# A change to a kernel

A Trainium2 kernel in Tile. Each change is traced through the code before it is run; then its result is given, and at the end why.

## The inputs

From the reference program:

~~~python
D_MODEL = 1024
BATCH = 1
SEQ = 1024
DEPTH = 1
GRID_W = 64
CTX_LEN = 256
HEAD_DIM = 64
NA_HEADS = 8
NA_WIDTH = NA_HEADS * HEAD_DIM
NA_WIN_H = 8
NA_WIN_W = 16
HY_WIDTH = D_MODEL // 2
HY_ORDER = 2
HY_SHORT = 3
HY_EMB = 33
HY_BANDS = (HY_EMB - 1) // 2
HY_FFN = 64
HY_FAST_DECAY = 0.3
HY_SLOW_DECAY = 1.5
HY_TARGET = 1e-2
HY_FILTER_SCALE = 0.008
HY_PROJ = (HY_ORDER + 1) * HY_WIDTH
FFN_HIDDEN = -(-(8 * D_MODEL) // (3 * 256)) * 256
N_MOD = 6
ROPE_THETA = 10000.0
RMS_EPS = 1e-6
NEG_INF = -1e30
IN_SPLITS = (NA_WIDTH, 2 * NA_WIDTH, 3 * NA_WIDTH, 3 * NA_WIDTH + HY_WIDTH,
             3 * NA_WIDTH + 2 * HY_WIDTH, 3 * NA_WIDTH + HY_PROJ, 3 * NA_WIDTH + HY_PROJ + D_MODEL)
IN_WIDTH = 3 * NA_WIDTH + HY_PROJ + 2 * D_MODEL
kernel_name = 'hybrid_na_hyena_dit_block'
_drawn_inputs = setup_inputs
def setup_inputs(seed: int = 0) -> dict:
    key = jax.random.key(seed)
    ks = jax.random.split(key, 32)
    f32 = jnp.float32
    def nrm(k, shape, scale):
        return jax.random.normal(k, shape, f32) * scale
    return {
        'x': nrm(ks[0], (BATCH, SEQ, D_MODEL), 1.0),
        'c': nrm(ks[1], (BATCH, D_MODEL), 1.0),
        'ctx': nrm(ks[2], (BATCH, CTX_LEN, D_MODEL), 1.0),
        'c_ctx': nrm(ks[3], (D_MODEL,), 1.0),
        'w_ada': nrm(ks[4], (DEPTH, D_MODEL, N_MOD * D_MODEL), D_MODEL ** -0.5),
        'b_ada': nrm(ks[5], (DEPTH, N_MOD * D_MODEL), 0.02),
        'norm1_g': 1.0 + nrm(ks[6], (DEPTH, D_MODEL), 0.02),
        'norm2_g': 1.0 + nrm(ks[7], (DEPTH, D_MODEL), 0.02),
        'w_in': nrm(ks[8], (DEPTH, D_MODEL, IN_WIDTH), D_MODEL ** -0.5),
        'na_rpb': nrm(ks[9], (DEPTH, NA_HEADS, 2 * NA_WIN_H - 1, 2 * NA_WIN_W - 1), 0.1),
        'hy_conv_w': nrm(ks[10], (DEPTH, HY_SHORT, HY_PROJ), HY_SHORT ** -0.5),
        'hy_conv_b': nrm(ks[11], (DEPTH, HY_PROJ), 0.02),
        'hy_ffn_w1': nrm(ks[12], (DEPTH, HY_EMB, HY_FFN), HY_EMB ** -0.5),
        'hy_ffn_b1': nrm(ks[13], (DEPTH, HY_FFN), 0.1),
        'hy_ffn_w2': nrm(ks[14], (DEPTH, HY_FFN, HY_FFN), HY_FFN ** -0.5),
        'hy_ffn_b2': nrm(ks[15], (DEPTH, HY_FFN), 0.1),
        'hy_sin_freq': 1.0 + nrm(ks[16], (DEPTH, HY_FFN), 0.05),
        'hy_ffn_w3': nrm(ks[17], (DEPTH, HY_FFN, 2 * HY_ORDER * HY_WIDTH), HY_FILTER_SCALE),
        'hy_bias': nrm(ks[18], (DEPTH, HY_ORDER, HY_WIDTH), 0.2),
        'w_na_o': nrm(ks[19], (DEPTH, NA_WIDTH, D_MODEL), NA_WIDTH ** -0.5),
        'w_hy_o': nrm(ks[20], (DEPTH, HY_WIDTH, D_MODEL), HY_WIDTH ** -0.5),
        'w_out': nrm(ks[21], (DEPTH, D_MODEL, D_MODEL), D_MODEL ** -0.5),
        'ffn_w1': nrm(ks[22], (DEPTH, D_MODEL, FFN_HIDDEN), D_MODEL ** -0.5),
        'ffn_w3': nrm(ks[23], (DEPTH, D_MODEL, FFN_HIDDEN), D_MODEL ** -0.5),
        'ffn_w2': nrm(ks[24], (DEPTH, FFN_HIDDEN, D_MODEL), FFN_HIDDEN ** -0.5),
        'final_g': 1.0 + nrm(ks[25], (D_MODEL,), 0.02),
    }
def setup_inputs(seed=0):
    import zlib
    import numpy as np
    out = dict(_drawn_inputs(seed))
    spreads = {}
    factors = {'norm1_g': 3.081, 'norm2_g': 6.051, 'na_rpb': 8.0, 'final_g': 2.835}
    for name, (base, spread) in spreads.items():
        noise = np.random.default_rng([zlib.crc32(name.encode()), seed]).standard_normal(out[name].shape)
        drawn = base * np.exp(spread * noise) if base else spread * noise
        out[name] = __import__('jax').numpy.asarray(drawn.astype(out[name].dtype))
    for name, factor in factors.items():
        out[name] = (out[name] * factor).astype(out[name].dtype)
    return out
~~~

## The kernel

This version passes the check below. Parts that the changes do not touch are left out, as marked.

~~~python
import math
from contextlib import ExitStack
import numpy as np
import concourse.bass as bass
import concourse.tile as tile
from concourse import mybir
from concourse.masks import make_identity
F32 = mybir.dt.float32
F32R = mybir.dt.float32r
AF = mybir.ActivationFunctionType
ALU = mybir.AluOpType
AX = mybir.AxisListType
PSUM = bass.MemoryType.PSUM
DRAM = bass.MemoryType.DRAM
P = 128
D = 1024
# ... lines 17 to 22 stand in the diff
S2 = math.sqrt(0.5)
RPB_FRONT = 144
RPB_LEN = 784
RPB_LOW = 95
RPB_WIN = 528
CBASE = (0, 8, 24, 32)
COFF = (15, 7, 7, -1)
TWO_PI = 2.0 * math.pi
C1 = 6.28125
C2 = TWO_PI - C1
MAGIC = 12582912.0
PI_LO = float(np.nextafter(np.float32(math.pi), np.float32(0)))
if PI_LO > math.pi:
    PI_LO = float(np.nextafter(np.float32(PI_LO), np.float32(0)))
def _constants():
    f32 = np.float32
# ... lines 39 to 41 left out
    fwd = np.zeros((4, P, 2, 3, P), f32)
    inv = np.zeros((4, P, 2, 3, P), f32)
    for ci, ks in enumerate(CLASSES):
        for j, kk in enumerate(ks):
# ... lines 46 to 49 left out
            fwd[ci, :, j, 0], fwd[ci, :, j, 1], fwd[ci, :, j, 2] = c, s, -s
            inv[ci, :, j, 0], inv[ci, :, j, 1], inv[ci, :, j, 2] = c.T, -s.T, s.T
    out["dft_f"], out["dft_i"] = fwd, inv
    L = T
# ... lines 54 to 59 left out
    out["feat"] = np.ascontiguousarray(np.concatenate([z.T, z[rev].T], 0))
    lo, hi = math.log(1e-2) / 1.5, math.log(1e-2) / 0.3
    deltas = np.abs(np.linspace(lo, hi, 512, dtype=f32))
    dec = np.exp((-t[:, None] * deltas[None, :]).astype(np.float64)).astype(f32) * f32(2.0 ** -10)
    drev = dec[rev].copy()
    drev[0] = 0.0
    both = np.stack([dec, drev], 1).reshape(4, 2, P, 2, 2, 256)
    out["decay"] = np.ascontiguousarray(both.transpose(4, 0, 3, 2, 1, 5)).reshape(2, 4, 2, P, 512)
    tok = np.arange(T)
    rows, cols = (tok // 64).astype(f32), (tok % 64).astype(f32)
    invf = (f32(10000.0) ** (-np.arange(16, dtype=f32) / f32(16))).astype(f32)
    cs, sn = np.zeros((P, T), f32), np.zeros((P, T), f32)
# ... lines 72 to 76 left out
    blk = lambda t: t.reshape(P, 2, 8, 4, 16).transpose(0, 1, 3, 2, 4).reshape(P, T)
# ... lines 78 to 83 left out
    for rb in range(2):
        for r in range(8):
            st = min(max(8 * rb + r - 4, 0), 8) - 4 * rb
            for k in range(12):
                if not st <= k < st + 8:
                    tab[r, 4 * rb:4 * rb + 4, k, :] = NEG
        for cb in range(4):
            for q in range(16):
                st = min(max(16 * cb + q - 8, 0), 48) - CBASE[cb]
                for k in range(32):
                    if not st <= k < st + 16:
# ... lines 95 to 98 left out
def _layout(i):
# ... lines 100 to 104 left out
    out["cc"] = C(np.stack([A("c")[0].reshape(8, P).T, A("c_ctx").reshape(8, P).T], -1))
# ... lines 106 to 108 left out
    out["ng"] = C(np.stack([A("norm1_g")[0].reshape(8, P).T, A("norm2_g")[0].reshape(8, P).T], 1))
# ... lines 110 to 124 left out
    for n, s in (("w_na_o", "wna"), ("w_hy_o", "why")):
        out[s] = C(A(n)[0].reshape(4, P, 8, P).transpose(2, 1, 0, 3)).reshape(8, P, 512)
    out["wout"] = C(A("w_out")[0].reshape(8, P, D))
    for n, s in (("ffn_w1", "w1"), ("ffn_w3", "w3")):
        out[s] = C(A(n)[0].reshape(8, P, NH, P).transpose(2, 1, 0, 3)).reshape(NH, P, D)
    out["w2"] = C(A("ffn_w2")[0].reshape(NH, P, D))
    out["fg"] = C(A("final_g")[None])
    return out
def _merged(*gens):
    live = [[g, n, 0] for g, n in gens]
    while live:
        live.sort(key=lambda e: (e[2] + 0.5) / e[1])
        e = live[0]
        try:
            n = next(e[0])
# ... lines 140 to 147 stand in the diff
class Block:
    def __init__(self, tc, a, out, dump=None):
        self.tc, self.nc, self.a, self.out = tc, tc.nc, a, out
        self.ready = {}
    def split(self, hi, lo, src):
        self.nc.scalar.copy(hi, src)
        self.nc.vector.tensor_sub(lo, src, hi.bitcast(F32))
    def weights(self, pool, src, n=D, tag="w"):
        nc = self.nc
        raw = pool.tile([P, D], F32, tag=tag + "r", name=tag + "r")[:, :n]
        nc.sync.dma_start(raw, src)
        hi = pool.tile([P, D], F32R, tag=tag + "h", name=tag + "h")[:, :n]
        lo = pool.tile([P, D], F32R, tag=tag + "l", name=tag + "l")[:, :n]
        self.split(hi, lo, raw)
        return hi, lo
    def gemm(self, ps, w, x, nk, width=512, pos=0):
        nc = self.nc
        (wh, wl), (xh, xl) = w, x
# ... lines 166 to 172 left out
    def setup(self, pool):
        nc, a = self.nc, self.a
        self.ident = pool.tile([P, P], F32, name="ident")
        make_identity(nc, self.ident)
# ... lines 177 to 193 left out
    def ada_early(self, pool, psf, ps):
        nc = self.nc
        b = pool.tile([P, 512], F32, tag="htmp", name="msb", bufs=3)
        nc.scalar.copy(b[:, 0:256], ps[:, 0:256])
        nc.vector.tensor_copy(b[:, 256:512], ps[:, 256:512])
        pt = psf.tile([P, 512], F32, tag="f", name="ada_t")
        for j in range(4):
            nc.tensor.transpose(pt[:, j * P:(j + 1) * P], b[:, j * P:(j + 1) * P], self.ident)
        v = pt.rearrange("p (k s j w) -> p s w j k", k=4, s=2, j=2)
        cols = lambda t: t.rearrange("p (j k) -> p j k", j=2)
        for w in range(2):
            sh, sc = cols(self.mod1[:, w, 1, :]), cols(self.mod1[:, w, 0, :])
            nc.vector.tensor_tensor(sh, v[:, 0, w], cols(self.bcol[:, 0, :]), op=ALU.add)
            nc.vector.tensor_tensor(sc, v[:, 1, w], cols(self.bcol[:, 1, :]), op=ALU.add)
            nc.vector.scalar_tensor_tensor(sc, sc, 1.0, cols(self.ng[:, 0, :]), op0=ALU.add, op1=ALU.mult)
# ... lines 209 to 215 left out
    def modulated(self, pool, psf, xs, n, mod, hi, lo):
        nc = self.nc
        for k in range(8):
            pt = psf.tile([P, 512], F32, tag="f", name="hT_ps")
            for j in range(n):
                nc.tensor.transpose(pt[:, j * P:(j + 1) * P], xs[j][:, k * P:(k + 1) * P], self.ident)
# ... lines 222 to 229 left out
    def hidden(self, pool, wpool, mp, hid, w3, hT, hcT, psf):
# ... lines 231 to 233 left out
        ps = psf.tile([P, 512], F32, tag="f", name="ada_ps")
        def load(j):
            x = pool.tile([P, D], F32, tag="x", name="x", bufs=10)
            nc.sync.dma_start(x, a["x"][j * P:(j + 1) * P, :] if j < 8 else a["ctx"][(j - 8) * P:(j - 7) * P, :])
            xs.append(x)
# ... lines 239 to 245 left out
        for k in range(8):
# ... lines 247 to 251 left out
            if k == 0:
                self.filter_hidden(mp, hid, psf)
            if 1 <= k < 5:
                load(k - 1)
            if k == 5:
                self.ready[4] = self.weights(wpool, a["w_in"][4])
        normed(0, 4, "rstd1")
        self.ada_early(pool, psf, ps)
        self.ready[5] = self.weights(wpool, a["w_in"][5])
        for j in range(4, 10):
            load(j)
        nc.gpsimd.dma_start(w3, a["fw3"])
        self.modulated(pool, psf, xs[0:4], 4, self.mod1[:, 0], hT[0][:, :, 0:512], hT[1][:, :, 0:512])
        normed(4, 6, "rstd1b")
        self.modulated(pool, psf, xs[4:8], 4, self.mod1[:, 0], hT[0][:, :, 512:T], hT[1][:, :, 512:T])
        self.modulated(pool, psf, xs[8:], 2, self.mod1[:, 1], hcT[0], hcT[1])
    def filter_hidden(self, pool, hid, psf):
# ... lines 269 to 271 left out
        z = pool.tile([66, T], F32, name="feat")
# ... lines 273 to 280 left out
        h1 = pool.tile([P, T], F32, name="fh1")
        for w, src, b, dst in ((w1, z, 0, h1), (w2, h1, 1, hid)):
            arg = pool.tile([P, T], F32, tag="farg", name="farg", bufs=1)
            kf = pool.tile([P, T], F32, tag="fkf", name="fkf", bufs=1)
            for h in range(2):
                sl = slice(h * 512, (h + 1) * 512)
                ps = psf.tile([P, 512], F32, tag="f", name="mlp_ps")
                nc.tensor.matmul(ps, w, src[:, sl], start=True, stop=True)
                nc.vector.tensor_scalar(arg[:, sl], ps, col[:, b:b + 1], col[:, 2:3], op0=ALU.add, op1=ALU.mult)
            nc.vector.tensor_scalar(kf, arg, 1.0 / TWO_PI, MAGIC, op0=ALU.mult, op1=ALU.add)
            nc.vector.tensor_scalar(kf, kf, MAGIC, None, op0=ALU.subtract)
            nc.vector.scalar_tensor_tensor(arg, kf, -C1, arg, op0=ALU.mult, op1=ALU.add)
            nc.vector.scalar_tensor_tensor(arg, kf, -C2, arg, op0=ALU.mult, op1=ALU.add)
            nc.vector.tensor_scalar(arg, arg, PI_LO, -PI_LO, op0=ALU.min, op1=ALU.max)
            nc.scalar.activation(dst, arg, AF.Sin)
    def filters(self, pool, psf, hid, w3):
        nc, a = self.nc, self.a
        for hf in range(2):
# ... lines 299 to 317 stand in the diff
                                               op0=ALU.mult, op1=ALU.add)
                x = pool.tile([P, 4, 2, 256], F32, tag="v8", name="fx")
                nc.vector.tensor_add(x[:, :, 0, :], v[1][:, :, 0, :], v[1][:, :, 1, :])
# ... lines 321 to 334 stand in the diff
        def level2(kappa, w):
            be = math.pi * (2 * kappa + 1) / 8
            t, g = math.tan(be), math.cos(be)
            x = pool.tile([P, 2, 2, 256], F32, tag="t4", name="x2")
            nc.vector.scalar_tensor_tensor(x[:, :, 0, :], w[:, 2:4, 1, :], t, w[:, 2:4, 0, :], op0=ALU.mult, op1=ALU.add)
            nc.vector.scalar_tensor_tensor(x[:, :, 1, :], w[:, 2:4, 0, :], -t, w[:, 2:4, 1, :], op0=ALU.mult, op1=ALU.add)
            fl = lambda u: u.rearrange("p a b c -> p (a b c)")
            for k, sg in ((kappa, g), (kappa + 4, -g)):
# ... lines 343 to 352 stand in the diff
            x = pool.tile([P, 2, 256], F32, tag="t2", name="x3", bufs=2)
            nc.vector.scalar_tensor_tensor(x[:, 0], b[:, 1, 1], t, b[:, 1, 0], op0=ALU.mult, op1=ALU.add)
# ... lines 355 to 366 stand in the diff
        nc.tensor.matmul(ps, m[:, 0], v.rearrange("p a b -> p (a b)"), start=True, stop=False)
# ... lines 368 to 374 stand in the diff
        nc.sync.dma_start(u, self.zd[o][hf])
        wp = pool.tile([P, 4, 2, 256], F32, tag="v8", name="wp")
        wm = pool.tile([P, 4, 2, 256], F32, tag="v8", name="wm")
        nc.vector.scalar_tensor_tensor(wp[:, :, 0, :], u[:, 4:8], S2, u[:, 0:4], op0=ALU.mult, op1=ALU.add)
        nc.scalar.mul(wp[:, :, 1, :], u[:, 4:8], -S2)
        nc.vector.scalar_tensor_tensor(wm[:, :, 0, :], u[:, 4:8], -S2, u[:, 0:4], op0=ALU.mult, op1=ALU.add)
        nc.scalar.mul(wm[:, :, 1, :], u[:, 4:8], S2)
        es = {}
        wk = {}
# ... lines 384 to 390 stand in the diff
                uv = us[j].rearrange("p (a b) -> p a b", a=2)
                t1 = pool.tile([P, 2, 256], F32, tag="t1", name="t1", bufs=1)
                t2 = pool.tile([P, 2, 256], F32, tag="t1b", name="t2", bufs=1)
                nc.vector.tensor_tensor(t1, uv, ks[:, 0:1, :].broadcast_to((P, 2, 256)), op=ALU.mult)
                nc.vector.tensor_tensor(t2, uv, ks[:, 1:2, :].broadcast_to((P, 2, 256)), op=ALU.mult)
# ... lines 396 to 402 stand in the diff
        def combine(ci, pb, bp):
            k = CLASSES[ci][0]
            e = pool.tile([P, 2, 2, 256], F32, tag="b", name="e", bufs=4)
            al = math.pi * (2 * k + 1) / 16
            t = math.tan(al)
            nc.vector.tensor_add(e[:, 0].rearrange("p a b -> p (a b)"), pb, bp)
            d = pool.tile([P, 2, 256], F32, tag="t2", name="d3", bufs=2)
            nc.vector.tensor_sub(d.rearrange("p a b -> p (a b)"), pb, bp)
            nc.vector.scalar_tensor_tensor(e[:, 1, 0], d[:, 1], -t, d[:, 0], op0=ALU.mult, op1=ALU.add)
            nc.vector.scalar_tensor_tensor(e[:, 1, 1], d[:, 0], t, d[:, 1], op0=ALU.mult, op1=ALU.add)
            es[k] = (e, math.cos(al))
            if ci % 2:
                kap = k - 4
                (ea, ca), (eb, cb) = es.pop(kap), es.pop(k)
                w = pool.tile([P, 4, 2, 256], F32, tag="v8", name="wk")
                d = pool.tile([P, 2, 2, 256], F32, tag="t4", name="d2")
                nc.vector.tensor_scalar_mul(ea[:, 1], ea[:, 1], ca)
                nc.vector.tensor_add(w[:, 0], ea[:, 0], eb[:, 0])
                nc.vector.tensor_sub(d[:, 0], ea[:, 0], eb[:, 0])
                nc.vector.scalar_tensor_tensor(w[:, 1], eb[:, 1], cb, ea[:, 1], op0=ALU.mult, op1=ALU.add)
                nc.vector.scalar_tensor_tensor(d[:, 1], eb[:, 1], -cb, ea[:, 1], op0=ALU.mult, op1=ALU.add)
                be = math.pi * (2 * kap + 1) / 8
                t = math.tan(be)
# ... lines 426 to 441 stand in the diff
        y = pool.tile([P, 8, 256], F32, tag="v8", name="yo")
        nc.vector.tensor_scalar_mul(w0[:, 2:4], w0[:, 2:4], c0)
        nc.vector.tensor_add(y[:, 0:2], w0[:, 0:2, 0, :], w2[:, 0:2, 0, :])
        nc.vector.scalar_tensor_tensor(y[:, 2:4], w2[:, 2:4, 0, :], c2, w0[:, 2:4, 0, :], op0=ALU.mult, op1=ALU.add)
        nc.vector.tensor_sub(fl(w0[:, 0:2]), fl(w0[:, 0:2]), fl(w2[:, 0:2]))
        nc.vector.scalar_tensor_tensor(fl(w0[:, 2:4]), fl(w2[:, 2:4]), -c2, fl(w0[:, 2:4]), op0=ALU.mult, op1=ALU.add)
        nc.vector.tensor_sub(y[:, 4:8], w0[:, :, 0, :], w0[:, :, 1, :])
        nc.vector.tensor_tensor(y[:, 0:4], y[:, 0:4], hx[:, 0:4], op=ALU.mult)
# ... lines 450 to 476 stand in the diff
            w = self.ready.pop(f)
            if i + 1 < len(chunks) and chunks[i + 1] not in self.ready:
                with self.tc.high_priority():
                    self.ready[chunks[i + 1]] = self.weights(wpool, self.a["w_in"][chunks[i + 1]])
            st = self.stg.tile([P, T], F32, tag="o", name="proj")
            ps = []
            for h in range(2):
                sl = slice(h * 512, (h + 1) * 512)
                ps.append(psg.tile([P, 512], F32, tag="g", name="in_ps"))
                self.gemm(ps[h], w, hT, 8, 512, h * 512)
                if f < 4:
                    nc.scalar.mul(st[:, sl].rearrange("p (c r i) -> p c r i", c=4, r=8),
                                  ps[h].rearrange("p (r c i) -> p c r i", r=8, c=4), 0.125)
                elif f < 12:
                    nc.scalar.copy(st[:, sl], ps[h])
                elif f < 24:
                    j = f - 12
                    c0, c1, c2, cb = (self.cw[:, j, n:n + 1] for n in range(4))
                    nc.scalar.activation(st[:, sl], ps[h], AF.Identity, bias=cb, scale=c1)
                    def tap(d0, d1, src, c):
                        nc.vector.scalar_tensor_tensor(st[:, d0:d1], src, c, st[:, d0:d1], op0=ALU.mult, op1=ALU.add)
                    if h == 0:
                        tap(1, 512, ps[0][:, 0:511], c0)
                        tap(0, 511, ps[0][:, 1:512], c2)
                    else:
                        tap(512, 513, ps[0][:, 511:512], c0)
                        tap(513, T, ps[1][:, 0:511], c0)
                        tap(511, T - 1, ps[1], c2)
# ... lines 505 to 514 stand in the diff
            elif f < 12:
                turn.append((st, 8, self.vd.rearrange("(n p) c -> p n c", p=P)[:, :, (f - 8) * P:(f - 7) * P]))
            elif f < 24:
                g, cc = j // 4, j % 4
                turn.append((st, 8, (self.zd[0] if g == 0 else self.hxd[g - 1])[cc // 2][:, :, (cc % 2) * P:(cc % 2 + 1) * P]))
            else:
                nc.gpsimd.dma_start(self.gd[f - 24], st)
            if 4 <= f < 12:
                sc = self.stg.tile([P, TC], F32, tag="oc", name="projc", bufs=1)
                nc.scalar.copy(sc, pc[:, 0:TC])
                if f < 8:
                    nc.gpsimd.dma_start(self.kcd[f - 4], sc)
                else:
                    turn.append((sc, 2, self.vcd.rearrange("(n p) c -> p n c", p=P)[:, :, (f - 8) * P:(f - 7) * P]))
            yield
    def attention(self, pool, kpool, prep, pss, pst, psy):
        nc, a = self.nc, self.a
        rope = [kpool.tile([P, T], F32, name=f"rope{j}") for j in range(4)]
        for j in range(4):
            nc.sync.dma_start(rope[j], a["rope"][j])
        hot = kpool.tile([P, P], F32R, name="hot")
        nc.gpsimd.dma_start(hot, a["hot"])
        mask = kpool.tile([P, 2, 384], F32R, name="mask")
        nc.gpsimd.dma_start(mask, a["mask"])
        vg = self.vd.rearrange("(r c) f -> r c f", c=64)
        nbias = 3
        bias = [kpool.tile([P, 640], F32, name=f"bias{i}") for i in range(nbias)]
        for b in bias:
            nc.vector.memset(b[:, 0:256], 0.0)
        swap = [i ^ 16 for i in range(32)]
        tiles = {}
        def prepare(pr):
# ... lines 547 to 555 left out
            tl["kr"] = [prep.tile([P, T], F32R, tag=n, name=n, bufs=2) for n in ("krh", "krl")]
            x = prep.tile([P, 512], F32, tag="raw", name="kcraw", bufs=3)
            nc.sync.dma_start(x[:, 0:TC], self.kcd[pr])
            tl["kc"] = [prep.tile([P, TC], F32R, tag=n, name=n, bufs=2) for n in ("kch", "kcl")]
            self.split(*tl["kc"], x[:, 0:TC])
            for h in range(2):
                sl = slice(512 * h, 512 * h + 512)
                for nm, src in (("k", self.qkd[4 + pr]), ("q", self.qkd[pr])):
                    x = prep.tile([P, 512], F32, tag="raw", name=nm + "raw", bufs=3)
                    nc.sync.dma_start(x, src[:, sl])
                    s = prep.tile([P, 512], F32, tag="shuf", name="shuf", bufs=2)
                    nc.vector.stream_shuffle(s, x, swap)
                    if nm == "q":
                        q = [prep.tile([P, 512], F32R, tag=n, name=n, bufs=3) for n in ("qh", "ql")]
                        self.split(*q, x)
                        tl["q"].append(q)
# ... lines 572 to 575 left out
                    if nm == "q":
                        q = [prep.tile([P, 512], F32R, tag=n, name=n, bufs=3) for n in ("qrh", "qrl")]
                        self.split(*q, x)
                        tl["qr"].append(q)
# ... lines 580 to 583 left out
        def scores(it, pr, rb, cb, hh):
# ... lines 585 to 593 left out
            kc = [t[b:b + 64] for t in tl["kc"]]
            ps = pss.tile([P, T], F32, tag="s", name="s_ps")
# ... lines 596 to 599 left out
            for i, (qq, kk) in enumerate(((1, 0), (0, 1), (0, 0))):
                nc.tensor.matmul(nb, qs[qq], kw[kk], start=False, stop=(i == 2))
            for i, (qq, kk) in enumerate(((1, 0), (0, 1), (0, 0))):
                nc.tensor.matmul(cx, qc[qq], kc[kk], start=(i == 0), stop=(i == 2))
# ... lines 604 to 611 left out
        def turn(pe):
            pt = pst.tile([P, T], F32, tag="t", name="pt_ps")
            for c in range(5):
                nc.tensor.transpose(pt[:, c * P:(c + 1) * P], pe[:, c * P:(c + 1) * P], self.ident)
            pts = pool.tile([P, 640], F32, tag="pts", name="pts", bufs=4)
            nc.scalar.copy(pts, pt[:, 0:640])
            return pts
        yrow = {}
        def values(pts, pr, rb, cb):
# ... lines 621 to 628 left out
            if rb == 0 and cb == 0:
                yrow[0] = pool.tile([P, T], F32, tag="yrow", name="yrow", bufs=2)
            dst = yrow[0].rearrange("p (r c) -> p r c", c=64)[:, 8 * rb:8 * rb + 8, 16 * cb:16 * cb + 16]
            nc.scalar.copy(dst, yp[:, 0:P].rearrange("p (r c) -> p r c", c=16))
# ... lines 633 to 636 left out
        yield
        one, two = {}, {}
        for it in range(len(items) + 4):
# ... lines 640 to 644 left out
            if 0 <= j < len(items):
                two[j] = turn(one.pop(j))
            j = it - 3
            if 0 <= j < len(items) and j % 2:
                values((two.pop(j - 1), two.pop(j)), *items[j][:3])
            if it % 2:
                yield
    def hyena_out(self, pool, wo, ps1):
        nc, a = self.nc, self.a
        yh = [pool.tile([P, 4, T], F32R, name=n, bufs=1) for n in ("yhh", "yhl")]
        for c in range(4):
            for h in range(2):
                sl = slice(h * 512, (h + 1) * 512)
                raw = pool.tile([P, 512], F32, tag="g", name="yhraw")
                nc.sync.dma_start(raw, self.yhd[c][:, sl])
                self.split(yh[0][:, c, sl], yh[1][:, c, sl], raw)
        yield
        for f in range(8):
            w = self.weights(wo, a["why"][f], 512, "wf")
            for h in range(2):
                sl = slice(h * 512, (h + 1) * 512)
                ps = ps1.tile([P, 512], F32, tag="f", name="hy_ps")
                self.gemm(ps, w, yh, 4, 512, h * 512)
                g = pool.tile([P, 512], F32, tag="g", name="ghy")
                nc.sync.dma_start(g, self.gd[8 + f][:, sl])
                nc.vector.tensor_tensor(g, ps, g, op=ALU.mult)
                nc.gpsimd.dma_start(self.hyd[f][:, sl], g)
                yield
    def ada_sums(self, pool):
        nc, a = self.nc, self.a
        for part in range(2, 6):
            acc = pool.tile([P, D], F32, tag="aacc", name="aacc", bufs=1)
            nc.vector.memset(acc, 0.0)
            nc.sync.dma_start(acc[0:1, :], a["b_ada"][0:1, part * D:(part + 1) * D])
            for k in range(8):
# ... lines 680 to 686 stand in the diff
        for h in range(2):
            sl = slice(h * 512, (h + 1) * 512)
            acc = pool.tile([P, 512], F32, tag="acc", name="acc")
            nc.sync.dma_start(acc, self.accd[part][:, sl])
            ps = psf.tile([P, 512], F32, tag="f", name="al_ps")
            if gate is not None:
                nc.tensor.matmul(ps, self.ones, acc, start=True, stop=True)
                nc.scalar.copy(gate[:, sl], ps)
                continue
            for k in range(4):
                nc.tensor.matmul(ps[:, 2 * k:2 * k + 2], acc[:, k * P:(k + 1) * P], self.ones[:, 0:2],
                                 start=True, stop=True)
            src = ps[:, 0:8].rearrange("p (k t) -> p k t", t=2)[:, :, 0]
            ks = slice(4 * h, 4 * h + 4)
            if part == 3:
                nc.vector.tensor_copy(self.mod2[:, 1, ks], src)
            else:
                nc.vector.scalar_tensor_tensor(self.mod2[:, 0, ks], src, 1.0, self.ng[:, 1, ks],
                                               op0=ALU.add, op1=ALU.mult)
        yield
    def run(self):
        tc, nc, a = self.tc, self.nc, self.a
        with ExitStack() as top:
            E = top.enter_context
            cpool = E(tc.tile_pool(name="const", bufs=1))
            dr = E(tc.tile_pool(name="scratch", bufs=1, space=DRAM))
            dt = lambda n, s: dr.tile(list(s), F32, name=n)
            self.spec = [[[[dt(f"spec{o}{h}{c}{j}", (P, 512)) for j in range(2)] for c in range(4)]
                          for h in range(2)] for o in range(2)]
            self.zd = [[dt(f"z{o}{h}", (P, 8, 256)) for h in range(2)] for o in range(2)]
            self.hxd = [[dt(f"hx{o}{h}", (P, 8, 256)) for h in range(2)] for o in range(2)]
            self.yhd = [dt(f"yh{c}", (P, T)) for c in range(4)]
            self.qkd = [dt(f"qk{c}", (P, T)) for c in range(8)]
            self.kcd = [dt(f"kc{c}", (P, TC)) for c in range(4)]
            self.vd = dt("vtok", (T, 512))
            self.vcd = dt("vctok", (TC, 512))
            self.yad = [dt(f"ya{c}", (P, T)) for c in range(4)]
            self.hyd = [dt(f"hyo{c}", (P, T)) for c in range(8)]
            self.accd = {j: dt(f"acc{j}", (P, D)) for j in range(2, 6)}
            self.gd = [dt(f"gate{c}", (P, T)) for c in range(16)]
            self.setup(cpool)
            with ExitStack() as s1:
                E1 = s1.enter_context
                hpool = E1(tc.tile_pool(name="hT", bufs=1))
# ... lines 731 to 737 stand in the diff
                w3 = fpool0.tile([P, D], F32, name="fw3")
                hcT = [fpool0.tile([P, 8, TC], F32R, name=n) for n in ("hcTh", "hcTl")]
                with tc.tile_pool(name="mlp", bufs=1, side="right") as mp:
                    with tc.tile_pool(name="x0", bufs=1, side="right") as xp:
                        self.hidden(xp, wpool, mp, hid, w3, hT, hcT, psf)
                self.stg = E1(tc.tile_pool(name="stg", bufs=2))
# ... lines 744 to 758 stand in the diff
                g1 = gp.tile([P, D], F32, name="g1")
                g2 = gp.tile([P, D], F32, name="g2")
                wf = E3(tc.tile_pool(name="wf", bufs=2))
                with ExitStack() as s4:
                    E4 = s4.enter_context
                    pss = E4(tc.tile_pool(name="pss", bufs=2, space=PSUM))
                    pst = E4(tc.tile_pool(name="pst", bufs=1, space=PSUM))
                    psy = E4(tc.tile_pool(name="psy", bufs=1, space=PSUM))
                    ps1 = E4(tc.tile_pool(name="ps1", bufs=1, space=PSUM))
                    kp = E4(tc.tile_pool(name="attk", bufs=1, side="right"))
                    pp = E4(tc.tile_pool(name="prep", bufs=2, side="right"))
                    ap = E4(tc.tile_pool(name="att", bufs=2))
                    hp = E4(tc.tile_pool(name="hyo", bufs=2))
                    lp = E4(tc.tile_pool(name="adal2", bufs=1))
                    def late():
                        for part, g in ((2, g1), (3, None), (4, None), (5, g2)):
                            yield from self.ada_late(lp, ps1, part, g)
                    _merge((self.attention(ap, kp, pp, pss, pst, psy), 35), (self.hyena_out(hp, wf, ps1), 17), (late(), 4))
                psf = E3(tc.tile_pool(name="psf3", bufs=8, space=PSUM))
                xpool = E3(tc.tile_pool(name="x1", bufs=1))
                x1 = [xpool.tile([P, D], F32, name=f"x1_{j}") for j in range(8)]
                with tc.tile_pool(name="w4b", bufs=3, side="right") as mp:
                    with tc.tile_pool(name="w4", bufs=2, side="right") as wp:
                        last = self.mix(wp, wf, mp, psf, g1, x1)
                    hp = E3(tc.tile_pool(name="h2", bufs=1))
                    h2 = [[hp.tile([P, 8, 512], F32R, name=f"h2{h}{n}") for n in "hl"] for h in range(2)]
                    with tc.tile_pool(name="n5", bufs=2) as np_:
                        for half in range(2):
# ... lines 787 to 789 left out
                            if half == 0:
                                self.ready["w1"] = self.weights(wf, a["w1"][0], D, "wf")
                                self.ready["w3"] = self.weights(wf, a["w3"][0], D, "wf")
                self.ffn(s3, wf, psf, g2, x1, h2)
    def mix(self, wp, wo, mp, psf, g1, x1):
        nc, a = self.nc, self.a
        ya = [wp.tile([P, 4, T], F32R, name=n, bufs=1) for n in ("yah", "yal")]
        for c in range(4):
            raw = wp.tile([P, T], F32, tag="yaraw", name="yaraw", bufs=4)
# ... lines 799 to 802 left out
        for f in range(8):
            wn = self.weights(wo, a["wna"][f], 512, "wf")
            raw = wp.tile([P, D], F32, tag="wor4", name="wor", bufs=2)
# ... lines 806 to 809 left out
            m = [mp.tile([P, T], F32R, tag=t, name=t) for t in ("mh", "ml")]
            for h in range(2):
# ... lines 812 to 814 left out
                ga = wp.tile([P, 2, 512], F32, tag="gate", name="gate")
# ... lines 816 to 820 left out
            gs.append((m, w))
# ... lines 822 to 843 left out
    def second_norm(self, np_, psf, x1, half, h2):
# ... lines 845 to 847 left out
        for jj in range(4):
            t = np_.tile([P, D], F32, tag="xn", name="xn", bufs=4)
            nc.scalar.activation(t, x1[4 * half + jj], AF.Square, accum_out=ssq[:, jj:jj + 1])
            xn.append(t)
# ... lines 852 to 855 left out
    def ffn(self, s3, wf, psf, g2, x1, h2):
        tc, nc, a = self.tc, self.nc, self.a
        wp = s3.enter_context(tc.tile_pool(name="w6", bufs=2))
        fg = wp.tile([P, D], F32, name="fg", bufs=1)
# ... lines 860 to 862 left out
        for c in range(NH):
            wa = self.ready.pop("w1", None) or self.weights(wf, a["w1"][c], D, "wf")
            wb = self.ready.pop("w3", None) or self.weights(wf, a["w3"][c], D, "wf")
            raw = wp.tile([P, D], F32, tag="w2r", name="w2r", bufs=1)
            nc.sync.dma_start(raw, a["w2"][c])
            nc.vector.tensor_tensor(raw, raw, g2, op=ALU.mult)
            w2 = [wp.tile([P, D], F32R, tag=t, name=t, bufs=G) for t in ("w2h", "w2l")]
            self.split(w2[0], w2[1], raw)
            g = [wp.tile([P, T], F32R, tag=t, name=t, bufs=G + 1) for t in ("gh", "gl")]
            for h in range(2):
# ... lines 873 to 875 left out
                pb = psf.tile([P, 512], F32, tag="f", name="b_ps")
                self.gemm(pb, wb, h2[h], 8)
                t = wp.tile([P, 512], F32, tag="silu", name="silu")
                nc.scalar.activation(t, pa, AF.Silu)
                nc.vector.tensor_tensor(t, pb, t, op=ALU.mult)
                self.split(g[0][:, sl], g[1][:, sl], t)
            gs.append((g, w2))
            if len(gs) < G:
                continue
            for j in range(8):
                self.rows(psf, x1[j], gs, j, "w2_ps")
                if c == NH - 1:
                    ssq = wp.tile([P, 1], F32, tag="ssq3", name="ssq3")
                    junk = wp.tile([P, D], F32, tag="w2r", name="junk3", bufs=1)
                    nc.scalar.activation(junk, x1[j], AF.Square, accum_out=ssq)
                    r = self.rstd(wp, ssq, 1, "rstd3")
# ... lines 892 to 896 left out
        self.pool, self.bufs = pool, bufs
    def tile(self, shape, dtype, tag, name, bufs=None):
        return self.pool.tile(shape, dtype, tag=tag, name=name, bufs=bufs or self.bufs.get(tag))
def program(nc, shapes):
    args = {n: nc.dram_tensor(f"in_{n}", s, F32, kind="ExternalInput").ap() for n, s in shapes.items()}
    out = nc.dram_tensor("out_y", (T, D), F32, kind="ExternalOutput").ap()
    with tile.TileContext(nc) as tc:
        Block(tc, args, out).run()
def kernel(**inputs):
    import concourse.bacc as bacc
    from concourse.bass_utils import run_bass_kernel_spmd
# ... lines 908 to 911 left out
    return np.asarray(r.results[0]["out_y"]).reshape(1, T, D)
~~~

## The check

Each version is built for the chip and then run in the instruction-level simulator with its race detector on. The run must end, and the outputs must be finite and agree with the reference within bounds. A version can fail by a data race, a semaphore race, a deadlock, NaN or inf, wrong values, a read of memory that it has not written, or a refusal by the build. The simulator fills memory that was never written with NaN and refuses most reads of bytes that still belong to an earlier tile. Tile gives a tile its slot at its first write; tiles of one tag take their slots in the order in which the code first writes them, while other ready work may be reordered; a deadlock over slots is found when the kernel is built.

## Change 1, to the kernel above

~~~diff
--- before.py
+++ after.py
@@ -17,6 +17,7 @@
 T = 1024
 TC = 256
 NH = 22
+SIDE = 360
 EPS = 1e-6
 NEG = -1e30
 CLASSES = ((0, 7), (4, 3), (2, 5), (6, 1))
@@ -140,8 +141,9 @@
         except StopIteration:
             live.remove(e)
             continue
-        e[2] += 1 if n is None else n
-        yield
+        n = 1 if n is None else n
+        e[2] += n
+        yield n
 def _merge(*gens):
     for _ in _merged(*gens):
         pass
@@ -299,19 +301,19 @@
             for o in range(2):
                 v = [pool.tile([P, 4, 2, 256], F32, tag="v8", name="fv") for _ in range(2)]
                 c0 = o * 512 + hf * 256
-                for n2 in range(8):
-                    if n2 % 2 == 0:
-                        for j in range(2):
-                            dec = pool.tile([P, 512], F32, tag="dec", name="dec", bufs=2)
-                            nc.sync.dma_start(dec, a["decay"][hf, n2 // 2, j])
-                            ps = psf.tile([P, 512], F32, tag="f", name="filt_ps")
-                            for n in range(2):
-                                nc.tensor.matmul(ps[:, n * 256:(n + 1) * 256],
-                                                 hid[64 * j:64 * j + 64, (n2 + n) * P:(n2 + n + 1) * P],
-                                                 w3[64 * j:64 * j + 64, c0:c0 + 256], start=True, stop=True)
-                            i = n2 % 4
-                            nc.vector.tensor_tensor(v[n2 // 4][:, i:i + 2, j, :], ps.rearrange("p (n c) -> p n c", n=2),
-                                                    dec.rearrange("p (n c) -> p n c", n=2), op=ALU.mult)
+                for n2 in range(0, 8, 2):
+                    for j in range(2):
+                        dec = pool.tile([P, 512], F32, tag="dec", name="dec", bufs=2)
+                        nc.sync.dma_start(dec, a["decay"][hf, n2 // 2, j])
+                        ps = psf.tile([P, 512], F32, tag="f", name="filt_ps")
+                        for n in range(2):
+                            nc.tensor.matmul(ps[:, n * 256:(n + 1) * 256],
+                                             hid[64 * j:64 * j + 64, (n2 + n) * P:(n2 + n + 1) * P],
+                                             w3[64 * j:64 * j + 64, c0:c0 + 256], start=True, stop=True)
+                        i = n2 % 4
+                        nc.vector.tensor_tensor(v[n2 // 4][:, i:i + 2, j, :], ps.rearrange("p (n c) -> p n c", n=2),
+                                                dec.rearrange("p (n c) -> p n c", n=2), op=ALU.mult)
+                    yield 1.3
                 b = pool.tile([1, 256], F32, tag="hb", name="hb", bufs=1)
                 nc.sync.dma_start(b, a["hbias"][0:1, o, hf, :])
                 nc.vector.scalar_tensor_tensor(v[0][0:1, 0, 0, :], b, 2.0 ** -10, v[0][0:1, 0, 0, :],
@@ -321,14 +323,18 @@
                 nc.vector.tensor_sub(x[:, :, 1, :], v[1][:, :, 1, :], v[1][:, :, 0, :])
                 fl = lambda t: t.rearrange("p a b c -> p (a b c)")
                 nc.vector.scalar_tensor_tensor(fl(v[1]), fl(x), S2, fl(v[0]), op0=ALU.mult, op1=ALU.add)
+                yield 4.6
                 nc.vector.scalar_tensor_tensor(fl(x), fl(x), -S2, fl(v[0]), op0=ALU.mult, op1=ALU.add)
-                yield
-                for ci, us in self.forward(pool, psf, v[1], x):
-                    for j in range(2):
-                        k = pool.tile([P, 512], F32, tag="ks", name="ks", bufs=3)
-                        nc.scalar.copy(k, us[j])
-                        nc.sync.dma_start(self.spec[o][hf][ci][j], k)
-                    yield
+                parts, spectra = self.forward(pool, psf, v[1], x)
+                for ci in range(5):
+                    if ci:
+                        for j, us in enumerate(spectra()):
+                            k = pool.tile([P, 512], F32, tag="ks", name="ks", bufs=3)
+                            nc.scalar.copy(k, us)
+                            nc.sync.dma_start(self.spec[o][hf][ci - 1][j], k)
+                    if ci < 4:
+                        parts()
+                        yield 5.4 if ci % 2 == 0 else 1.9
     def forward(self, pool, psf, wp, wm):
         nc = self.nc
         bs = {}
@@ -343,10 +349,13 @@
                 b = pool.tile([P, 2, 2, 256], F32, tag="b", name="b", bufs=4)
                 nc.vector.scalar_tensor_tensor(fl(b), fl(x), sg, fl(w[:, 0:2]), op0=ALU.mult, op1=ALU.add)
                 bs[k] = b
-        level2(0, wp)
-        for ci, (k, kc) in enumerate(CLASSES):
-            if ci == 2:
-                level2(2, wm)
+        classes = list(range(4))
+        queue = []
+        def parts():
+            ci = classes.pop(0)
+            if ci % 2 == 0:
+                level2(ci, wm if ci else wp)
+            k = CLASSES[ci][0]
             b = bs[k]
             al = math.pi * (2 * k + 1) / 16
             t, g = math.tan(al), math.cos(al)
@@ -355,12 +364,14 @@
             nc.vector.scalar_tensor_tensor(x[:, 1], b[:, 1, 0], -t, b[:, 1, 1], op0=ALU.mult, op1=ALU.add)
             m = pool.tile([P, 2, 3, P], F32, tag="mat", name="matf")
             nc.sync.dma_start(m, self.a["dft_f"][ci])
-            us = []
             for j in range(2):
                 av = pool.tile([P, 2, 256], F32, tag="a", name="a")
                 nc.vector.scalar_tensor_tensor(av, x, -g if j else g, b[:, 0], op0=ALU.mult, op1=ALU.add)
-                us.append(self.dft(psf, m[:, j], av))
-            yield ci, us
+                queue.append((m[:, j], av))
+        def spectra():
+            for _ in range(2):
+                yield self.dft(psf, *queue.pop(0))
+        return parts, spectra
     def dft(self, psf, m, v):
         nc = self.nc
         ps = psf.tile([P, 512], F32, tag="f", name="dft_ps")
@@ -368,7 +379,7 @@
         nc.tensor.matmul(ps[:, 0:256], m[:, 1], v[:, 1], start=False, stop=False)
         nc.tensor.matmul(ps[:, 256:512], m[:, 2], v[:, 0], start=False, stop=True)
         return ps
-    def conv(self, pool, psf, o, hf):
+    def conv(self, pool, psf, psg, o, hf):
         nc = self.nc
         fl = lambda t: t.rearrange("p a b c -> p (a b c)")
         u = pool.tile([P, 8, 256], F32, tag="v8", name="u")
@@ -384,7 +395,7 @@
         def product(ci, us):
             m = pool.tile([P, 2, 3, P], F32, tag="mat", name="mati")
             nc.sync.dma_start(m, self.a["dft_i"][ci])
-            pb = []
+            ys = []
             for j in range(2):
                 ks = pool.tile([P, 2, 256], F32, tag="k", name="k")
                 nc.sync.dma_start(ks, self.spec[o][hf][ci][j])
@@ -396,7 +407,10 @@
                 y = pool.tile([P, 2, 256], F32, tag="y", name="y")
                 nc.vector.tensor_sub(y[:, 0], t1[:, 0], t2[:, 1])
                 nc.vector.tensor_add(y[:, 1], t1[:, 1], t2[:, 0])
-                pb.append(self.dft(psf, m[:, j], y))
+                ys.append((m[:, j], y))
+            return ys
+        def inverse(ys):
+            pb = [self.dft(psf, *y) for y in ys]
             bp = pool.tile([P, 512], F32, tag="bp", name="bp")
             nc.scalar.copy(bp, pb[1])
             return pb[0], bp
@@ -426,16 +440,24 @@
                 nc.vector.scalar_tensor_tensor(w[:, 2:4, 0, :], d[:, :, 1, :], -t, d[:, :, 0, :], op0=ALU.mult, op1=ALU.add)
                 nc.vector.scalar_tensor_tensor(w[:, 2:4, 1, :], d[:, :, 0, :], t, d[:, :, 1, :], op0=ALU.mult, op1=ALU.add)
                 wk[kap] = (w, math.cos(be))
-        us, pbs = {}, {}
-        fwd = self.forward(pool, psf, wp, wm)
-        for st in range(6):
+        us, ys, pbs = {}, {}, {}
+        parts, spectra = self.forward(pool, psf, wp, wm)
+        for st in range(7):
+            n = 0
+            if 1 <= st < 5:
+                us[st - 1] = list(spectra())
+            if 2 <= st < 6:
+                pbs[st - 2] = inverse(ys.pop(st - 2))
+            if st >= 3:
+                combine(st - 3, *pbs.pop(st - 3))
+                n += 2 if st % 2 else 7
             if st < 4:
-                ci, us[st] = next(fwd)
+                parts()
+                n += 1.9 if st % 2 else 5.4
             if 1 <= st < 5:
-                pbs[st - 1] = product(st - 1, us.pop(st - 1))
-            if st >= 2:
-                combine(st - 2, *pbs.pop(st - 2))
-            yield 2.8
+                ys[st - 1] = product(st - 1, us.pop(st - 1))
+                n += 4
+            yield n
         hx = pool.tile([P, 8, 256], F32, tag="v8", name="hx")
         nc.sync.dma_start(hx, self.hxd[o][hf])
         (w0, c0), (w2, c2) = wk[0], wk[2]
@@ -450,27 +472,29 @@
         nc.vector.scalar_tensor_tensor(y[:, 4:8], y[:, 4:8], S2, hx[:, 4:8], op0=ALU.mult, op1=ALU.mult)
         if o == 0:
             nc.gpsimd.dma_start(self.zd[1][hf], y)
-        else:
-            for c in range(2):
-                st = self.stg.tile([P, T], F32, tag="o", name="yhT")
-                for h in range(2):
-                    ps = psf.tile([P, 512], F32, tag="f", name="yh_ps")
-                    for n in range(4):
-                        nc.tensor.transpose(ps[:, n * P:(n + 1) * P], y[:, 4 * h + n, c * P:(c + 1) * P], self.ident)
-                    nc.scalar.copy(st[:, h * 512:(h + 1) * 512], ps)
-                nc.gpsimd.dma_start(self.yhd[2 * hf + c], st)
-        yield 2.8
-    def tokens(self, psf, src, n, dst):
+            yield 7
+            return
+        yield 7
+        for c in range(2):
+            st = self.stg.tile([P, T], F32, tag="o", name="yhT")
+            for h in range(2):
+                ps = psg.tile([P, 512], F32, tag="c", name="yh_ps", bufs=1)
+                for n in range(4):
+                    nc.tensor.transpose(ps[:, n * P:(n + 1) * P], y[:, 4 * h + n, c * P:(c + 1) * P], self.ident)
+                nc.scalar.copy(st[:, h * 512:(h + 1) * 512], ps)
+            nc.gpsimd.dma_start(self.yhd[2 * hf + c], st)
+        yield 0.1
+    def tokens(self, psg, src, n, dst):
         nc = self.nc
         for h in range((n + 3) // 4):
             m = min(4, n - 4 * h)
-            ps = psf.tile([P, 512], F32, tag="f", name="tm_ps")
+            ps = psg.tile([P, 512], F32, tag="c", name="tm_ps", bufs=1)
             for j in range(m):
                 nc.tensor.transpose(ps[:, j * P:(j + 1) * P], src[:, (4 * h + j) * P:(4 * h + j + 1) * P], self.ident)
             st = self.stg.tile([P, 4, P], F32, tag="tm", name="tm")
             nc.scalar.copy(st[:, :m].rearrange("p a b -> p (a b)"), ps[:, :m * P])
             nc.gpsimd.dma_start(dst[:, 4 * h:4 * h + m], st[:, :m])
-    def project(self, chunks, wpool, psg, psf, hT, hcT):
+    def project(self, chunks, wpool, psg, hT, hcT):
         nc = self.nc
         turn = []
         for i, f in enumerate(chunks):
@@ -505,10 +529,10 @@
                 else:
                     nc.scalar.activation(st[:, sl], ps[h], AF.Sigmoid)
             if 4 <= f < 12:
-                pc = psf.tile([P, 512], F32, tag="f", name="ctx_ps")
+                pc = psg.tile([P, 512], F32, tag="c", name="ctx_ps", bufs=1)
                 self.gemm(pc[:, 0:TC], w, hcT, 8, TC)
             for t in turn:
-                self.tokens(psf, *t)
+                self.tokens(psg, *t)
             turn = []
             if f < 8:
                 nc.gpsimd.dma_start(self.qkd[f], st)
@@ -680,7 +704,7 @@
                 w = pool.tile([P, D], F32, tag="wal", name="wal", bufs=1)
                 nc.sync.dma_start(w, a["w_ada"][k, :, part * D:(part + 1) * D])
                 nc.vector.scalar_tensor_tensor(acc, w, self.cs[:, k, 0:1], acc, op0=ALU.mult, op1=ALU.add)
-                yield
+                yield 1.2
             nc.gpsimd.dma_start(self.accd[part], acc)
     def ada_late(self, pool, psf, part, gate):
         nc = self.nc
@@ -731,7 +755,7 @@
                 hT = [hpool.tile([P, 8, T], F32R, name=n) for n in ("hTh", "hTl")]
                 wpool = E1(tc.tile_pool(name="w", bufs=2))
                 psg = E1(tc.tile_pool(name="psg", bufs=2, space=PSUM))
-                psf = E1(tc.tile_pool(name="psf", bufs=6, space=PSUM))
+                psf = E1(tc.tile_pool(name="psf", bufs=5, space=PSUM))
                 first = ExitStack()
                 fpool0 = first.enter_context(tc.tile_pool(name="filt0", bufs=1, side="right"))
                 hid = fpool0.tile([P, T], F32, name="hid")
@@ -744,15 +768,15 @@
                 def side():
                     with tc.tile_pool(name="filt", bufs=3, side="right") as fp:
                         fgen = self.filters(_Bufs(fp, t4=1, mat=2, a=2, b=4), psf, hid, w3)
-                        yield from _merged((fgen, 20), (self.ada_sums(fp), 32))
+                        yield from _merged((fgen, 97), (self.ada_sums(fp), 39))
                     first.close()
                     with tc.tile_pool(name="conv", bufs=4, side="right") as cp:
                         cp = _Bufs(cp, t4=2, bp=2)
                         for o in range(2):
                             for hf in range(2):
-                                yield from self.conv(cp, psf, o, hf)
+                                yield from self.conv(cp, psf, psg, o, hf)
                 order = list(range(4, 24)) + list(range(4)) + list(range(24, 40))
-                _merge((side(), 124), (self.project(order, wpool, psg, psf, hT, hcT), 40))
+                _merge((side(), SIDE), (self.project(order, wpool, psg, hT, hcT), 40))
             with ExitStack() as s3:
                 E3 = s3.enter_context
                 gp = E3(tc.tile_pool(name="gates", bufs=1))
~~~

### Trace

1. The diff, hunk by hunk:
   - `SIDE = 360` is new, a Python weight.
   - `_merged` yields its own increment.
   - `filters` has a loop over `n2` in steps of two, new yields, and `forward` split into `parts` and `spectra`. Tags: v8, dec, hb, b, t2, t4, mat, a, ks; PSUM tag f.
   - `forward` puts `(m[:, j], av)` on `queue`, and a later call runs `dft`.
   - `conv` gains the argument `psg`, runs seven steps, and has `product` split from `inverse` through `ys`. The yh transposes move to `psg` tag "c", `bufs=1`.
   - `tokens` takes its PSUM tile from `psg` tag "c", `bufs=1`.
   - `project` drops `psf`, and `pc` also moves to `psg` tag "c", `bufs=1`.
   - `ada_sums` yields 1.2.
   - `psf` goes from 6 to 5 buffers.
   - `side` and `_merge` get new weights and arguments.

2. PSUM space. `psg` has tag "g" with 2 banks and now tag "c" with 1, and `psf` has 5. The total is 8 banks of 2 KiB, which is what the Trainium skill's PSUM page gives per partition. Each `[P, 512]` fp32 tile fills one bank. It fits.

3. The merge. `e[2] += n` and `yield n` change only the interleaving. Every yield left bare still counts as 1, and in `conv` step 0 yields 5.4, so no step receives None by accident. `_merge` ignores the value. Closed.

4. `filters`. The old loop acted only on even `n2`, and `range(0, 8, 2)` gives the same 0, 2, 4, 6. Index `i` is 0, 2, 0, 2 and `v[n2 // 4]` is 0, 0, 1, 1, so both tiles are filled. `x` is rewritten with -S2 before `forward(…, v[1], x)` is called, although a yield falls between the write of `v[1]` and that rewrite. Does anything read or replace `x` during that yield? From the pool of `x`, `ada_sums` uses only aacc and wal, and `project` uses none of its tiles, so nothing does.

5. The `queue` in `filters`. At ci=0, `parts()` fills two "a" slots of 2. At ci=1, `spectra()` pops both and runs `dft`, then `parts()` writes two more. At ci=4, `spectra()` takes the last pair and stores it to `self.spec[o][hf][3][j]`. The index `ci - 1` gives 0..3. One mat tile is live when the next is taken, against 2 slots. `level2(ci, wm if ci else wp)` gives kappa 0 with wp and kappa 2 with wm, as before. Closed.

6. `conv` steps with numbers:
   - st=0: parts 0.
   - st=1: us 0, parts 1, ys 0.
   - st=2: us 1, inverse 0, parts 2, ys 1.
   - st=3: us 2, inverse 1, combine 0, parts 3, ys 2.
   - st=4: us 3, inverse 2, combine 1, ys 3.
   - st=5: inverse 3, combine 2.
   - st=6: combine 3.

   Every class is produced and consumed once.

7. Are 5 banks of `psf` enough there? At st=3 the live tiles are pb[0] of class 0, the two us of class 2 and the two of inverse 1, which makes 5. pb[1] of class 0 was released by its copy to `bp`. `combine(0)` needs only class 0's pb[0] and bp, and bp has 2 slots. The next us pair follows the combine and the product that free banks. It fits exactly.

8. The other `conv` tags:
   - Tag "b" has 4 slots. First writes run b0, b4, b2, b6, e0, e4, e2, e6. b0 and b4 are finished in parts 0 and 1, so e0 and e4 find slots, and e0 and e4 are released at combine 1, ahead of e2 and e6.
   - Tag "v8" has 4 slots. At the end wk0, wk2, hx and yo are live, which is four. u, wp and wm are finished by then.
   - Tag "y" holds two of 4, and "mat" at most two of 4.

   No shortage.

9. Tag "c" has a single slot and three users. In `project`, for 4 <= f < 12, the order is:
   - `pc = psg.tile(... tag="c" ... bufs=1)` and `self.gemm(pc[:, 0:TC], w, hcT, 8, TC)`, the first write of `pc`;
   - `for t in turn: self.tokens(psg, *t)`, where each `ps` is a tag "c" tile first written by a transpose;
   - only later `nc.scalar.copy(sc, pc[:, 0:TC])`, the one read of `pc`.

   Does the late copy hang the slot? It could be scheduled earlier than the transposes, since it names none of their tiles. The question is whether anything else holds it back.

10. The copy writes `sc`, from `self.stg.tile([P, TC], F32, tag="oc", name="projc", bufs=1)`, a single slot. Chunks are taken in the order 4, 5, … from `list(range(4, 24))`.
    - f=4..7: `turn` is empty. `sc` goes out by `nc.gpsimd.dma_start(self.kcd[f - 4], sc)`, which frees it without tag "c". Passes.
    - f=8: `turn` is empty at the loop. `turn` receives `(st, 8, …)`, then pc(8) is copied to sc(8) and `turn` receives `(sc, 2, …)`. sc(8) now stays live until the transposes of the next chunk.
    - f=9: pc(9) is written by the gemm and takes the only "c" slot. `tokens` for st(8) wants two tm_ps tiles and for sc(8) wants one, all on tag "c".

11. Following the waits at f=9:
    - tm_ps needs the "c" slot, held by pc(9) until `copy(sc(9), pc(9))`.
    - That copy needs the "oc" slot, held by sc(8) until its transposes in `tokens`.
    - Those transposes write a tm_ps tile, which needs the "c" slot.

    The cycle is closed. Could reordering let tm_ps go before pc(9)? Tiles of one tag are first written in code order, and the gemm into pc(9) comes before the transposes, so it cannot. Could yh_ps free anything? It is only one more claimant on "c". Before the change pc and tm_ps drew on the six-slot `psf` tag "f", so tm_ps found another bank and sc(8) was released.

12. Remaining users of "c". In `conv` yh_ps is read by `nc.scalar.copy(st[:, …], ps)` straight after its four transposes, so each use is self-contained. It writes `st` of tag "o" with 2 slots. This second place adds no cycle that is needed for the finding. Operands are legal: transposes write fp32 to PSUM and ScalarE reads it.

13. Weighing. The filter and convolution pipelines keep their data and fit their slots, the five banks of `psf` exactly. The one-slot tag "c" together with the one-slot tag "oc" makes a circular wait at the second value chunk, f=9. It does not depend on timing or on the merge weights, since all its members lie inside one step of `project`. The forecast is that the scheduler cannot place the instructions and reports a deadlock over slots when the kernel is built.

Verdict before the run: it deadlocks (chance of passing: 4 in 100).

### Result

The version deadlocked.

~~~text
DeadlockException: Deadlock detected!
Tile tm_ps_1380 (needed by I-1381, InstMatmult from kernel.py::493) is waiting for a slot of tag 'c' of pool 'psg' (bufs=1); all of that tag's slots are held by ctx_ps_1355.
Tile wh_1602 (needed by I-1604, InstTensorCopy from kernel.py::155) is waiting for a slot of tag 'wh' (without tag= or offset=, a tile's tag is its name) of pool 'w' (bufs=2); all of that tag's slots are held by wh_1298, wh_1435.
Tile projc_1402 (needed by I-1403, InstTensorCopy from kernel.py::548) is waiting for a slot of tag 'oc' of pool 'stg' (bufs=1); all of that tag's slots are held by projc_1252.
Tile wr_1898 (needed by I-1899, InstDMACopy from kernel.py::160) is waiting for a slot of tag 'wr' (without tag= or offset=, a tile's tag is its name) of pool 'w' (bufs=2); all of that tag's slots are held by wr_1600, wr_1789.
Tile proj_1439 (needed by I-1465, InstTensorCopy from kernel.py::515) is waiting for a slot of tag 'o' of pool 'stg' (bufs=2); all of that tag's slots are held by proj_1174, proj_1302.
Tile in_ps_1607 (needed by I-1608, InstMatmult from kernel.py::172) is waiting for a slot of tag 'g' of pool 'psg' (bufs=2); all of that tag's slots are held by in_ps_1440, in_ps_1466.
If the tiles on a line above must be live at the same time, raise bufs= for their tag or give some of them another tag.
  line 934, in kernel: program(nc, {n: v.shape for n, v in arrays.items()})
  line 927, in program: with tile.TileContext(nc) as tc:
~~~

## Trying a fix

Steps 9 to 11 found this fault. `tm_ps_1380` waits for the only 'c' slot, held by `ctx_ps_1355`; `projc_1402` waits for the only 'oc' slot, held by `projc_1252`, whose transposes come after the gemm into `pc`. A repair must let them take 'c' first.

~~~diff
--- before.py
+++ after.py
@@ -529,10 +529,10 @@
                 else:
                     nc.scalar.activation(st[:, sl], ps[h], AF.Sigmoid)
+            for t in turn:
+                self.tokens(psg, *t)
+            turn = []
             if 4 <= f < 12:
                 pc = psg.tile([P, 512], F32, tag="c", name="ctx_ps", bufs=1)
                 self.gemm(pc[:, 0:TC], w, hcT, 8, TC)
-            for t in turn:
-                self.tokens(psg, *t)
-            turn = []
             if f < 8:
                 nc.gpsimd.dma_start(self.qkd[f], st)
~~~

The transposes of the previous chunk now take 'c' before `pc`, each released by its copy into `tm`. The previous `sc` is then free when the copy out of `pc` needs 'oc'. No space is added. The remaining risk is `yh_ps` beside a pending `turn`, with two 'o' slots; by the weights, the o=1 convolutions come after chunk 23, when `turn` is empty. The five `psf` banks are exactly enough, so a pass is likely. Chance of passing: 90 in 100.

The patched version passed the check.

The run confirms that the reordered build finishes and passes the check; it was not run on a chip. The patch cures the fault for the check and keeps every buffer count. The text before the run says that a repair must let the transposes take "c" first, but that is only one way: a second "oc" slot would let the copy out of `pc` run and free "c". The patch gives up the `pc` gemm running before the `tokens` copies: `pc` now waits for the last `tm_ps` to leave "c". The forecast's margins, `yh_ps` beside a pending `turn` and the five `psf` banks, were not tested alone.

## Why change 1 failed

The deciding rule, from the stated check, is that tiles of one tag are first written in code order, so `tm_ps` cannot go ahead of `pc` when the gemm stands first. The single "oc" slot also stands in the passing kernel, with the same order of gemm and transposes. There `pc` and `tm_ps` came from `psf` tag "f" with six slots, so a held `pc` left other banks free.

On a chip. The build stops while the instructions are being ordered, so no program exists and nothing reaches a chip.

The trace in hindsight. The forecast of the trace was right, and step 11 decided it. Step 10 placed the safe trips correctly: for f=4..7 `sc` leaves by `kcd`, and at f=8 `turn` is still empty.

Recounted, the banks are 2 + 1 + 5 = 8, and the `conv` peak at st=3 is 1 + 2 + 2 = 5. The patched version leaves both as they were and passes, which supports steps 2, 7 and 8. The failing build alone did not test steps 7 and 8. Step 9 took it that `gemm` writes `pc`, although part of the body of `gemm` is left out. The message bears this out, since ctx_ps_1355 holds the slot. Step 13 puts all members of the circle inside one step of `project`, but sc(8), which holds the "oc" slot, is written one step earlier. Its transposes and the other waits do fall in the step of f=9, so the forecast stands.

To carry over. When tiles move to a tag with fewer slots, list that tag's first writes in code order. At each first write that finds all slots held, check whether the read that would free one must write a tile of another tag whose slots are also all held, with their release waiting behind the next tile of the first tag. Run the loop to the first trip that carries work over from the trip before, here f=9.
